# A change to a kernel

A Trainium2 kernel in Tile. Each change is traced through the code before it is run; then its result is given, and at the end why.

## The inputs

From the reference program:

~~~python
D_MODEL = 1024
BATCH = 1
SEQ = 512
DEPTH = 2
N_MIXERS = 2
RMS_EPS = 1e-6
GM_CHUNK = 128
GM_WIDTH = 2 * D_MODEL
GM_GROUPS = 8
GM_GROUP_DIM = GM_WIDTH // GM_GROUPS
RET_QK_DIM = 256
RET_HEADS = D_MODEL // RET_QK_DIM
RET_V_DIM = 2 * D_MODEL // RET_HEADS
RET_CHUNK = 128
ROPE_BASE = 10000.0
D_FF = 4 * D_MODEL
N_A = (DEPTH + 1) // 2
N_B = DEPTH // 2
kernel_name = "hybrid_gmlp_retention_trunk"
_drawn_inputs = setup_inputs
def setup_inputs(seed: int = 0) -> dict:
    key = jax.random.key(seed)
    ks = jax.random.split(key, 16)
    f32 = jnp.float32
    nrm = lambda k, shape, scale: jax.random.normal(k, shape, f32) * scale
    return {
        "x": nrm(ks[0], (BATCH, SEQ, D_MODEL), 1.0),
        "norm_mix_g": 1.0 + nrm(ks[1], (DEPTH, D_MODEL), 0.02),
        "norm_ffn_g": 1.0 + nrm(ks[2], (DEPTH, D_MODEL), 0.02),
        "a_w_in": nrm(ks[3], (N_A, D_MODEL, 2 * GM_WIDTH), D_MODEL ** -0.5),
        "a_b_in": nrm(ks[4], (N_A, 2 * GM_WIDTH), 0.02),
        "a_v_norm_g": 1.0 + nrm(ks[5], (N_A, GM_WIDTH), 0.02),
        "a_w_s": nrm(ks[6], (N_A, GM_GROUPS, GM_CHUNK, GM_CHUNK), GM_CHUNK ** -0.5),
        "a_b_s": 1.0 + nrm(ks[7], (N_A, GM_GROUPS, GM_CHUNK), 0.02),
        "a_w_out": nrm(ks[8], (N_A, GM_WIDTH, D_MODEL), GM_WIDTH ** -0.5),
        "b_w_in": nrm(ks[9], (N_B, D_MODEL, 2 * RET_HEADS * (RET_QK_DIM + RET_V_DIM)), D_MODEL ** -0.5),
        "b_head_norm_g": 1.0 + nrm(ks[10], (N_B, RET_HEADS * RET_V_DIM), 0.02),
        "b_w_out": nrm(ks[11], (N_B, RET_HEADS * RET_V_DIM, D_MODEL), (RET_HEADS * RET_V_DIM) ** -0.5),
        "mlp_w1": nrm(ks[12], (DEPTH, D_MODEL, D_FF), D_MODEL ** -0.5),
        "mlp_w2": nrm(ks[13], (DEPTH, D_FF, D_MODEL), D_FF ** -0.5),
        "final_norm_g": 1.0 + nrm(ks[14], (D_MODEL,), 0.02),
    }
def setup_inputs(seed=0):
    import zlib
    import numpy as np
    out = dict(_drawn_inputs(seed))
    spreads = {}
    factors = {'a_b_in': 2.947,
     'a_v_norm_g': 16.573,
     'a_b_s': 18.127,
     'b_head_norm_g': 147.601,
     'final_norm_g': 23.462,
     'norm_ffn_g': 4.578}
    for name, (base, spread) in spreads.items():
        noise = np.random.default_rng([zlib.crc32(name.encode()), seed]).standard_normal(out[name].shape)
        drawn = base * np.exp(spread * noise) if base else spread * noise
        out[name] = __import__('jax').numpy.asarray(drawn.astype(out[name].dtype))
    for name, factor in factors.items():
        out[name] = (out[name] * factor).astype(out[name].dtype)
    return out
~~~

## The kernel

This version passes the check below. Parts that the changes do not touch are left out, as marked.

~~~python
from contextlib import ExitStack
import numpy as np
import concourse.bass as bass
import concourse.tile as tile
from concourse import mybir
from concourse.masks import make_identity
from concourse._compat import with_exitstack
F32 = mybir.dt.float32
F32R = mybir.dt.float32r
I32 = mybir.dt.int32
AF = mybir.ActivationFunctionType
ALU = mybir.AluOpType
PSUM = bass.MemoryType.PSUM
P = 128
T = 512
D = 1024
KD = D // P
NT = T // P
FF = 4096
GW = 2048
H = 4
DK = 256
DV = 512
EPS = 1e-6
class Raw:
    def __init__(self, src, parts=1, adds=(), over=None):
# ... lines 27 to 32 stand in the diff
        return self.split >= self.uses and (self.next is None or self.next.free())
class Piece:
    def __init__(self, raw, view, shape, raws=(), make=None, over=None):
        self.raws, self.view, self.shape = [raw, *raws], view, shape
        self.make, self.over = make, over
        self.src = self.hi = self.lo = None
def pieces_f(w, rows, cols):
    out = []
    for c in range(cols[0], cols[1], 256):
        raw = Raw(w[rows[0] : rows[1], c : c + 256].rearrange("(k p) n -> p k n", p=P))
        for i in range(2):
            out.append(Piece(raw, (slice(None), slice(None), slice(i * P, (i + 1) * P)), [P, 8, P]))
    return out
def pieces_t(w, rows, cols, parts=1):
    out = []
    for r in range(rows[0], rows[1], 512):
        raw = Raw(w[r : r + 512, cols[0] : cols[1]].rearrange("(k p) n -> p k n", p=P), parts)
        for i in range(2):
            out.append(Piece(raw, (slice(None), slice(2 * i, 2 * i + 2), slice(None)), [P, 2, 512]))
    return out
def pieces_o(w, rows, cols):
    out = []
    for c in range(cols[0], cols[1], 512):
        raw = Raw(w[rows[0] : rows[1], c : c + 512].rearrange("(k p) n -> p k n", p=P))
        for i in range(2):
            out.append(Piece(raw, (slice(None), slice(None), slice(i * 256, (i + 1) * 256)), [P, 4, 256]))
    return out
@with_exitstack
def trunk(ctx, tc, x, norm_mix_g, norm_ffn_g, a_w_in, a_b_in, a_v_norm_g, a_w_s, a_b_s, a_w_out,
          b_w_in, b_head_norm_g, b_w_out, mlp_w1, mlp_w2, final_norm_g, trig, decay, out):
    nc = tc.nc
    ctx.enter_context(tc.manual_schedule())
    keep = ctx.enter_context(tc.tile_pool(name="keep", bufs=1))
    wts = ctx.enter_context(tc.tile_pool(name="wts", bufs=3))
    bigp = ctx.enter_context(tc.tile_pool(name="bigp", bufs=17))
    work = ctx.enter_context(tc.tile_pool(name="work", bufs=2))
    psum = ctx.enter_context(tc.tile_pool(name="psum", bufs=6, space=PSUM))
    LOOK = 3
    extra = []
    def big(shape, dt, name):
        return bigp.tile(shape, dt, tag="big", name=name)
    def tmp(name, tag, bufs=2):
        return work.tile([P, T], F32, tag=tag, name=name, bufs=bufs)
    def zt(name):
        return tmp(name, "z", 4)
    def acc(name):
        return psum.tile([P, 512], F32, tag="acc", name=name, bufs=6)
    def mis(name):
        return psum.tile([P, 512], F32, tag="mis", name=name, bufs=2)
    def f32(ap):
        return ap.bitcast(F32)
    ident = keep.tile([P, P], F32, name="ident")
    onesr = keep.tile([P, P], F32R, name="onesr")
    rows = keep.tile([P, P], F32, name="rows")
    rows2 = keep.tile([16, P], F32, name="rows2")
    gT = keep.tile([P, 80], F32, name="gT")
    wide = keep.tile([P, D], F32, name="wide")
    rbc, r2bc = wide[:, 0:T], wide[:, T:D]
    r4 = keep.tile([P, NT], F32, name="r4")
    ssqv = keep.tile([P, NT, 4], F32, name="ssqv")
    rs4 = keep.tile([P, NT], F32, name="rs4")
    ssf = keep.tile([P, NT, 2], F32, name="ssf")
    ms0 = keep.tile([P, NT], F32, name="ms0")
    mhalf = keep.tile([P, 2 * NT], F32, name="mhalf")
# ... lines 97 to 103 stand in the diff
    make_identity(nc, ident)
    nc.gpsimd.memset(rows, 1.0)
    nc.gpsimd.memset(mhalf, -0.5)
    nc.gpsimd.memset(mone, -1.0)
    nc.gpsimd.tensor_tensor(out=two, in0=ident[:, 0:64], in1=ident[:, 64:P], op=ALU.add)
    vecs = [
        norm_mix_g.rearrange("l (k p) -> (l k) p", p=P),
        norm_ffn_g.rearrange("l (k p) -> (l k) p", p=P),
        a_v_norm_g.rearrange("l (k p) -> (l k) p", p=P),
        b_head_norm_g.rearrange("l (k p) -> (l k) p", p=P),
        a_b_in[0:1, 0:GW].rearrange("l (k p) -> (l k) p", p=P),
    ]
    nc.scalar.dma_start(out=rows2, in_=vecs[0])
    nc.scalar.activation(ssqv[:, 0, :], mhalf[:, 0:NT], AF.Gelu_apprx_tanh)
    nc.scalar.copy(out=onesr, in_=rows)
    MIX, FFN, VG, HG, BU = 0, 16, 32, 48, 64
    order, steps, raws, pending = [], [], [], []
    may, hold = {"extra": True}, []
    pos = {"raw": 0, "piece": 0, "low": 0, "done": 0}
    def load_part(r):
        s = r.src.shape[1] // r.parts
        i = r.done
        nc.sync.dma_start(out=r.tile[:, i * s : (i + 1) * s, :], in_=r.src[:, i * s : (i + 1) * s, :])
        r.done += 1
    def place(r):
        a, shape, name = raws.index(r), [P] + list(r.src.shape[1:]), f"raw{raws.index(r)}"
        if r.next is not None:
            return big(shape, F32, name)
        used = [x.slot for x in raws[:a] if x.slot is not None and not x.free()]
        if used.count("own") < 2:
            r.slot = "own"
            return wts.tile(shape, F32, tag="raw", name=name, bufs=2)
        for i, t in enumerate(extra if r.extra else ()):
            if i not in used:
                r.slot = i
                return t.rearrange("p (a b) -> p a b", a=shape[1])
        return None
# ... lines 141 to 146 stand in the diff
                r.tile, r.done = r.over.tile, r.parts
            elif r.tile is None:
                t = place(r)
                if t is None:
                    return
                r.tile = t
            while r.done < r.parts:
                load_part(r)
            if hold is not None:
                hold.append(r)
            else:
                add_up(r)
            pos["raw"] += 1
    def add_up(r):
        for src in r.adds:
            nc.gpsimd.dma_start(out=r.tile, in_=src, accum_op=ALU.add)
    def release():
        nonlocal hold
        held, hold = hold, None
        for r in held:
            add_up(r)
    def prep_tiles(i):
        p = order[i]
        p.hi = wts.tile(p.shape, F32R, tag="wH", name=f"wH{i}", bufs=4)
        p.lo = wts.tile(p.shape, F32R, tag="wL", name=f"wL{i}", bufs=3)
    def prep(upto, low=None):
        low = upto if low is None else low
        while pos["piece"] < min(upto, len(order)):
            p = order[pos["piece"]]
# ... lines 176 to 194 left out
    def launch(g):
        if next(g, "end") != "end":
            pending.append(g)
    def advance():
        for g in list(pending):
            if next(g, "end") == "end":
                pending.remove(g)
# ... lines 202 to 217 left out
    def do(fn):
        step(lambda: fn())
    def mm3(ps, ah, al, bh, bl, start, stop, resumed=False):
        for i, (a, b) in enumerate(((ah, bh), (ah, bl), (al, bh))):
            nc.tensor.matmul(ps, lhsT=a, rhs=b, start=start and i == 0, stop=stop and i == 2, skip_group_check=resumed)
    state = {}
# ... lines 224 to 236 left out
    def squares(k, gcol):
# ... lines 238 to 240 left out
        else:
            sq = tmp(f"sq{gcol}_{k}", "sq")
            nc.scalar.activation(sq, xT[k], AF.Square)
            nc.gpsimd.tensor_tensor(out=state["ssq"], in0=state["ssq"], in1=sq, op=ALU.add)
    def rsqrt(dst, a, n):
        nc.gpsimd.tensor_tensor(out=dst, in0=a, in1=mhalf[:, 0:n], op=ALU.pow)
# ... lines 247 to 251 left out
    def split(src, name, low=nc.vector):
        tag = "uz" if src.shape[1] == T else "small"
        hi, lo = [work.tile(list(src.shape), F32R, tag=tag, name=f"{name}_{i}", bufs=2) for i in range(2)]
        nc.scalar.copy(out=hi, in_=src)
        low.tensor_tensor(out=lo, in0=src, in1=f32(hi), op=ALU.subtract)
        return hi, lo
    def stats(ssq, dst, scale, name, power=mhalf):
        hi, lo = split(ssq, f"st_{name}", nc.gpsimd)
        yield
        ps = mis(f"st_{name}")
        nc.tensor.matmul(ps, lhsT=onesr, rhs=hi, start=True, stop=False)
        nc.tensor.matmul(ps, lhsT=onesr, rhs=lo, start=False, stop=True)
        own = tmp(f"own_{name}", "uz")
        a = work.tile([P, NT], F32, tag="ms", name=f"ms_{name}", bufs=2)
# ... lines 266 to 272 left out
    def wide_stats(ssq, dst, scale, name):
        hi, lo = split(ssq, f"st_{name}", nc.gpsimd)
        yield
        ps = mis(f"st_{name}")
        nc.tensor.matmul(ps, lhsT=onesr, rhs=hi, start=True, stop=False)
        nc.tensor.matmul(ps, lhsT=onesr, rhs=lo, start=False, stop=True)
        own = tmp(f"own_{name}", "uz")
        a, r = [work.tile([P, 8], F32, tag=t, name=f"{t}_{name}", bufs=1) for t in ("wa", "wr")]
        mask = two.unsqueeze(1).broadcast_to([P, 8, 64])
        nc.vector.tensor_tensor(out=by_half(own), in0=by_half(ps), in1=mask, op=ALU.mult)
        nc.vector.tensor_reduce(out=a, in_=by_half(own), op=ALU.add, axis=mybir.AxisListType.X)
        nc.vector.tensor_scalar(out=a, in0=a, scalar1=scale, scalar2=EPS, op0=ALU.mult, op1=ALU.add)
        rsqrt(r, a, 8)
        yield
        part = work.tile([P, 8], F32R, tag="wp", name=f"wp_{name}", bufs=1)
        nc.scalar.copy(out=part, in_=r)
        nc.vector.tensor_sub(out=part[64:P, :], in0=r[64:P, :], in1=f32(part[64:P, :]))
        dg = work.tile([P, T], F32R, tag="uz", name=f"dg_{name}", bufs=2)
        nc.vector.tensor_tensor(out=by_half(dg), in0=mask, in1=f32(part).unsqueeze(2).broadcast_to([P, 8, 64]), op=ALU.mult)
        yield
        ps = mis(f"bc_{name}")
        nc.tensor.matmul(ps, lhsT=onesr, rhs=dg, start=True, stop=True)
        nc.scalar.copy(out=dst, in_=ps)
# ... lines 296 to 302 left out
        ps = mis(f"bc_{name}")
        nc.tensor.matmul(ps, lhsT=onesr, rhs=d[0], start=True, stop=False)
        nc.tensor.matmul(ps, lhsT=onesr, rhs=d[1], start=False, stop=True)
        nc.scalar.copy(out=dst, in_=ps)
# ... lines 307 to 322 left out
    def feat(p, bufs, evac, name, behind=None, bank=acc, first=False):
        def run(p):
            ps = bank(name)
            mm_f(p, ps, *bufs(), range(8), 7)
            advance()
            refill()
            if first:
                launch(evac(ps))
            if behind:
                behind()
            if not first:
                launch(evac(ps))
        step(run, p)
    def feat_late(p, q, bufs, evacs, name, cut, behind=None):
        def run(p, q):
# ... lines 338 to 344 left out
            if behind:
                behind()
            launch(evacs[0](pa))
            launch(evacs[1](pb))
        step(run, p, q)
    def tokens(plist, bufs, evac, name, behind=None, last=None, banks=(acc,) * 4):
        accs = {}
        behind = behind or {}
        def one(i):
            def run(p):
                if i == 0:
                    for n in range(NT):
                        accs[n] = banks[n](f"{name}_{n}")
                aH, aL = bufs()
                for n in range(NT):
                    s = slice(n * P, (n + 1) * P)
                    for k in range(2):
                        kk = 2 * i + k
                        mm3(accs[n], aH[kk][:, s], aL[kk][:, s], p.hi[:, k, :], p.lo[:, k, :], kk == 0, kk == 7)
                advance()
                refill()
                if i in behind:
                    behind[i]()
                if i == 3:
                    for n in range(NT):
                        launch(evac(n, accs[n]))
            return run
        for i, p in enumerate(plist[:2] if last else plist):
            step(one(i), p)
        if last:
            step(lambda *ps: last(bufs, accs, evac, *ps), *plist[2:])
# ... lines 376 to 384 stand in the diff
        t4 = Raw(part(1, 0), adds=[part(1, 0)], over=t2)
        wraws = [Raw(part(0, 0)), t1, Raw(part(1, 0)), t2, Raw(part(1, 1)), Raw(part(0, 1), adds=[part(1, 1)]), t4]
        pl = [[Piece(r, (slice(None), slice(2 * i, 2 * i + 2), slice(None)), [P, 2, 512]) for i in range(2)] for r in wraws]
        parts, banks = {}, {}
        BANK = "acbacda" if apart else "acbacaa"
        FIRST = (0, 1, 2, 5) if apart else (0, 1, 2)
        OUT = [[((0, 0), ALU.add)], [((1, 1), ALU.add)], [((0, 0), ALU.add)], [((0, 1), ALU.subtract)], [((0, 1), ALU.add)],
               [((1, 1), ALU.subtract)], [((1, 0), ALU.add)]]
# ... lines 393 to 401 stand in the diff
        def one(s, i):
            then = dict(zip(plan, plan[1:])).get(s)
            def run(p):
                bk = BANK[s]
                if i == 0 and s in FIRST:
                    banks[bk] = [acc(f"sm{name}{bk}{t}") for t in range(2)]
                for t in range(2):
                    for k in range(2):
                        kk = 2 * i + k
                        mm3(banks[bk][t], *parts[s](kk, t), p.hi[:, k, :], p.lo[:, k, :], s in FIRST and kk == 0, kk == 3, True)
                advance()
                refill()
                if i == 0 and then is not None:
                    form(then)
                if (s, i) in behind:
                    behind[s, i]()
# ... lines 418 to 429 stand in the diff
        def ending(p, q):
            (m, n), op = OUT[plan[-1]][0]
            for t in range(2):
                bk = banks[BANK[plan[-1]]][t]
# ... lines 434 to 441 stand in the diff
                parts[s] = a(s)
        turns = [lambda s=s: [step(one(s, i), pl[s][i]) for i in range(2)] for s in plan]
        if last:
            turns[-1] = lambda: step(ending, *pl[plan[-1]])
        return t1, form, turns
    lo_t, hi_t = slice(0, T // 2), slice(T // 2, T)
    def half(v):
        return v.rearrange("p (k t) -> p k t", t=T // 2)
    def side_split(sp):
        return lambda k, t: tuple(sp[:, j, k, t * P : (t + 1) * P] for j in range(2))
    def side_acts(b, name):
        sums = {}
        def block(h, ts, c):
            return aF[b + h][:, 2 * c : 2 * c + 2, ts]
        def src(s, c):
            if s in (0, 2, 6):
                return block(*((0, lo_t), None, (1, lo_t), None, None, None, (1, hi_t))[s], c)
            if s == 1:
                sums["s", c] = half(tmp(f"sa{name}{c}", "uz"))
                nc.vector.tensor_sub(out=sums["s", c], in0=block(0, hi_t, c), in1=block(1, hi_t, c))
            elif s == 3:
                nc.vector.tensor_sub(out=sums["s", c], in0=sums["s", c], in1=block(0, lo_t, c))
            elif s == 4:
                nc.vector.tensor_add(out=sums["s", c], in0=sums["s", c], in1=block(1, lo_t, c))
            else:
                sums["d", c] = half(tmp(f"sd{name}{c}", "sq"))
                nc.vector.tensor_sub(out=sums["d", c], in0=block(0, lo_t, c), in1=block(0, hi_t, c))
                return sums["d", c]
            return sums["s", c]
        def make(s):
            sp = big([P, 2, 4, T // 2], F32R, f"sp{name}{s}")
            vs = []
            for c in range(2):
                vs.append(src(s, c))
                nc.scalar.copy(out=sp[:, 0, 2 * c : 2 * c + 2, :], in_=vs[c])
            for c in range(2):
                hi, lo = (sp[:, j, 2 * c : 2 * c + 2, :] for j in range(2))
                nc.vector.tensor_sub(out=lo, in0=vs[c], in1=f32(hi))
            return side_split(sp)
        return make
    def side_h(gcol, name):
        sums = {}
        def g(k):
            return gT[:, gcol + k : gcol + k + 1]
        def scaled(c, k0, ts):
# ... lines 487 to 495 left out
        def make(s):
            if s in (0, 2, 6):
                k0, t0 = ((0, 0), None, (4, 0), None, None, None, (4, 2))[s]
# ... lines 499 to 502 left out
            vs = []
# ... lines 504 to 517 left out
            for c in range(2):
                hi, lo = (sp[:, j, 2 * c : 2 * c + 2, :] for j in range(2))
# ... lines 520 to 526 left out
    v_raw, gu, yH, yL, bx = {}, {}, {}, {}, {}
# ... lines 528 to 541 left out
        ps = mis(f"g_t{lo}")
# ... lines 543 to 545 left out
        ps = (mis, acc)[k // 2 % 2](f"xt{k}")
# ... lines 547 to 569 left out
    def evac_v(j):
        def ev(n, ps):
            if n == 0:
                v_raw[j] = big([P, NT, 512], F32, f"v{j}")
            z, v = zt(f"vz{j}_{n}"), v_raw[j][:, n, :]
            nc.vector.scalar_tensor_tensor(out=z, in0=ps, scalar=r4[:, n : n + 1], in1=bx[j], op0=ALU.mult, op1=ALU.add)
            nc.scalar.activation(v, z, AF.Gelu_apprx_tanh)
            for _ in range(2 + n if j == 0 else 0):
                yield
            nc.scalar.activation(z, v, AF.Square, accum_out=ssqv[:, n, j : j + 1])
# ... lines 580 to 587 left out
        s = work.tile([P, NT], F32, tag="ms", name="ssv", bufs=2)
# ... lines 589 to 597 left out
    def evac_u(f):
        def ev(ps):
            j, c = f // 4, f % 4
            if c == 0:
                gu[j] = big([P, 4, T], F32, f"gu{j}")
            while "rbc" not in state:
                yield
            z = zt(f"uz{f}")
            nc.vector.tensor_mul(z, ps, rbc)
            nc.scalar.activation(gu[j][:, c, :], z, AF.Gelu_apprx_tanh, bias=gT[:, BU + f : BU + f + 1])
        return ev
    def gate(f):
        j, c, g = f // 4, f % 4, f // 2
        ps = mis(f"sg{f}")
        for n in range(NT):
            nc.tensor.matmul(ps[:, n * P : (n + 1) * P], lhsT=v_raw[j][:, n, c * P : (c + 1) * P], rhs=bx["ws"][:, 1, g, :], start=True, stop=True)
        def gen():
            if c == 0:
                yH[j] = big([P, 4, T], F32R, f"yH{j}")
                yL[j] = big([P, 4, T], F32R, f"yL{j}")
            s = zt(f"sg{f}")
            nc.vector.scalar_tensor_tensor(
                out=s.rearrange("p (n t) -> p n t", t=P),
                in0=ps.rearrange("p (n t) -> p n t", t=P),
                scalar=gT[:, VG + f : VG + f + 1],
                in1=bx["bs"][:, g : g + 1, :].broadcast_to([P, NT, P]),
                op0=ALU.mult,
                op1=ALU.add,
            )
            nc.gpsimd.tensor_tensor(out=s, in0=s, in1=gu[j][:, c, :], op=ALU.mult)
            yield
            nc.scalar.copy(out=yH[j][:, c, :], in_=s)
            yield
            nc.vector.tensor_sub(out=yL[j][:, c, :], in0=s, in1=f32(yH[j][:, c, :]))
        launch(gen())
    def evac_x(gcol=None, scaled=False):
        def ev(i, ps):
            if scaled:
                t = tmp(f"xs{i}", "uz")
                nc.vector.tensor_mul(t, ps, r2bc)
                nc.vector.tensor_add(xT[i], xT[i], t)
            else:
                nc.vector.tensor_add(xT[i], xT[i], ps)
            if gcol is not None:
                norm_chunk(i, gcol)
        return ev
    def out_piece(p, i, h, name, gcol=None, between=None, behind=None, act=None, bank=acc, scaled=False):
        ev = evac_x(gcol, scaled)
        hi, lo = act or (yH, yL)
        def run(p):
            for t in range(2):
                ps = bank(f"{name}{h}_{i}{t}")
                mm_o(p, t, ps, hi[h], lo[h])
                if t == 1:
                    advance()
                    refill()
                    if behind:
                        behind()
                elif between:
                    between()
                ev(2 * i + t, ps)
        step(run, p)
    def nxt(g, times=1):
        return lambda: [next(g, None) for _ in range(times)]
# ... lines 662 to 721 left out
        fresh.update((n, m) for n in range(2) for m in range(2))
# ... lines 723 to 739 left out
    for what in "puupupuupupupup":
# ... lines 741 to 775 left out
    aH, aL, aF, tok = {}, {}, {}, {}
    def evac_n(l, q, i):
        def ev(ps):
            b = 2 * q + i // 4
            if i % 4 == 0:
                aF[b] = big([P, 4, T], F32, f"aF{l}{q}_{i}")
            a = aF[b][:, i % 4, :]
            if l == 1:
                nc.scalar.activation(a, ps, AF.Relu)
                nc.scalar.activation(a, a, AF.Square)
                return iter(())
            return evac_0(ps, a, i)
# ... lines 788 to 801 left out
    def split_a(l, i):
# ... lines 803 to 806 left out
        h, lo, a = aH[b][:, i % 4, :], aL[b][:, i % 4, :], aF[b][:, i % 4, :]
        nc.scalar.copy(out=h, in_=a)
# ... lines 809 to 811 left out
    def dense(l, hooks):
        pl = pieces_f(mlp_w1[l], (0, D), (0, 1024))
# ... lines 814 to 817 left out
        for q in range(3 if l == 0 else 2):
            pl = pieces_f(mlp_w1[l], (0, D), (1024 * (q + 1), 1024 * (q + 2)))
            _, form, products = seven(mlp_w2[l], 1024 * q, 0, side_acts(2 * q, f"{l}{q}"), tok, f"{l}{q}", (0, 1, 2, 3, 5, 4, 6) if q == 2 else range(7), scaled=l == 1)
            do(lambda f=form: f(0))
            i = j = 0
            for what in "upupupupuupuupp" if q == 2 else "upupupupupupupu":
# ... lines 824 to 828 left out
                else:
                    feat(pl[i], hs, evac_n(l, q + 1, i), f"up{l}{q + 1}_{i}", bank=mis)
                    i += 1
                    if q == 2 and i == 8:
                        do(lambda: [split_a(l, i) for i in range(2)])
        if l == 0:
            do(lambda: extra.clear())
    def got_rbc(l, g):
        next(g, None)
        state["rbc", l] = True
    nrm_f0 = norm("ffn0")
    def tok0():
        for c in range(2):
            tok[c] = big([P, NT, 512], F32, f"ytok{c}")
        fresh.update((n, m) for n in range(2) for m in range(2))
    def down_last(gcol, ahead):
        pl = pieces_f(mlp_w2[0], (3072, 4096), (0, D))
        ev = evac_x(gcol)
        def back(i):
            ps = mis(f"yt{i}")
            for n in range(NT):
                nc.tensor.transpose(ps[:, n * P : (n + 1) * P], tok[i // 4][:, n, (i % 4) * P : (i % 4 + 1) * P], ident)
            nc.vector.tensor_add(xT[i], xT[i], ps)
        def evac(i):
            return lambda ps: (ev(i, ps), iter(()))[1]
        feat_late(pl[0], pl[1], last_acts, (evac(0), evac(1)), "dn0", 4, lambda: (back(0), back(1)))
        for i in range(2, 8):
            feat(pl[i], last_acts, evac(i), f"dn0_{i}", lambda i=i: back(i))
            if i in ahead:
                ahead[i]()
    do(tok0)
    dense(0, {2: nxt(nrm_f0), 3: nxt(nrm_f0), 4: nxt(nrm_f0), 5: lambda: got_rbc(0, nrm_f0)})
# ... lines 861 to 892 stand in the diff
            yield
        m = [zt(f"m{h}{which}{i}") for i in range(4)]
        nc.vector.tensor_mul(m[0], pa, cos)
        nc.vector.tensor_mul(m[3], pa, sin)
        nc.vector.tensor_mul(m[1], pb, sin)
        nc.vector.tensor_mul(m[2], pb, cos)
        nc.gpsimd.tensor_tensor(out=m[0], in0=m[0], in1=m[1], op=ALU.subtract)
        nc.gpsimd.tensor_tensor(out=m[2], in0=m[2], in1=m[3], op=ALU.add)
        yield
        if h == 0:
            yield
        for i, mm in ((0, m[0]), (1, m[2])):
# ... lines 905 to 911 stand in the diff
            pl = pieces_f(bw, (0, D), (c0, c0 + DK))
            got = []
            def evac(ps, which=which, got=got):
                got.append(ps)
# ... lines 916 to 935 stand in the diff
        qh, ql = qk[h]
        n = T - j * P
        ps = mis(f"sc{h}{j}")
        js, iss = slice(j * P, (j + 1) * P), slice(j * P, T)
        for d in range(2):
            mm3(ps[:, :n], qh[:, 2 + d, js], ql[:, 2 + d, js], qh[:, d, iss], ql[:, d, iss], d == 0, d == 1)
# ... lines 942 to 1065 stand in the diff
            tok[c] = big([P, NT, 512], F32, f"xtok{c}")
        ps = mis(f"tt{c}{n}")
        for k in range(4):
            nc.tensor.transpose(ps[:, k * P : (k + 1) * P], xT[4 * c + k][:, n * P : (n + 1) * P], ident)
        nc.scalar.copy(out=tok[c][:, n, :], in_=ps)
    nrm_f1 = norm_squares("ffn1")
    def half_done(n, c):
        xv = tok[c][:, n, :]
        nc.scalar.activation(tmp(f"fsq{c}{n}", "sq"), xv, AF.Square, accum_out=ssf[:, n, c : c + 1])
        nc.vector.tensor_scalar(out=ms0[:, n : n + 1], in0=ssf[:, n, c : c + 1], scalar1=1.0 / D, scalar2=EPS, op0=ALU.mult, op1=ALU.add)
        nc.gpsimd.tensor_tensor(out=xv, in0=xv, in1=wide[:, 512 * c : 512 * (c + 1)], op=ALU.mult)
    fin = {}
    def total(n, c):
        nc.scalar.activation(tmp(f"fsq{c}{n}", "sq"), tok[c][:, n, :], AF.Square, accum_out=ssf[:, n, c : c + 1])
    def root(n, c):
        a, y = [work.tile([P, 1], F32, tag=f"f{i}", name=f"f{i}_{n}", bufs=2) for i in "ay"]
        nc.vector.scalar_tensor_tensor(out=a, in0=ssf[:, n, c : c + 1], scalar=1.0 / D, in1=ms0[:, n : n + 1], op0=ALU.mult, op1=ALU.add)
        rsqrt(y, a, 1)
        fin[n] = y
    def way_out(n, c):
        for i in (0, 1) if c is None else (c, 1 - c):
            cols, o = slice(512 * i, 512 * (i + 1)), zt(f"out{i}{n}")
            if i == c:
                nc.vector.scalar_tensor_tensor(out=o, in0=tok[i][:, n, :], scalar=fin[n], in1=wide[:, cols], op0=ALU.mult, op1=ALU.mult)
            else:
                nc.scalar.activation(o, tok[i][:, n, :], AF.Copy, scale=fin[n])
            (nc.sync if i == c or c is None else nc.scalar).dma_start(out=out[0, n * P : (n + 1) * P, cols], in_=o)
    def first_out():
        prep(len(order))
# ... lines 1095 to 1119 left out
    pl = pieces_f(mlp_w1[1], (0, D), (3072, 4096))
    hooks2, hooks3 = {}, {}
    _, form2, prod2 = seven(mlp_w2[1], 2048, 0, side_acts(4, "12"), tok, "12", (0, 1, 2, 3, 5, 4, 6), hooks2, scaled=True)
# ... lines 1123 to 1132 left out
    left = {"p": list(prod2), "P": list(prod3)}
    for what in "upupuupuupuuppPpPPPPPP":
# ... lines 1135 to 1146 left out
        raws[0].tile = raws[0].tile or place(raws[0])
# ... lines 1148 to 1160 left out
        for _ in range(n):
# ... lines 1162 to 1168 left out
    for fn, ps in steps:
# ... lines 1170 to 1176 left out
def _tables():
# ... lines 1178 to 1182 left out
    trig = np.stack([np.cos(ang).T, np.sin(ang).T], axis=1).astype(f)
    lg = np.log((f(1.0) - f(2.0) ** (f(-5.0) - np.arange(H, dtype=f))).astype(f)).astype(np.float64)
    diff = np.arange(T)[None, :] - np.arange(P)[:, None]
    dec = np.where(diff[None] >= 0, np.exp(lg[:, None, None] * np.maximum(diff, 0)[None]), 0.0)
    dec = (dec * DK**-0.5).astype(f).transpose(1, 0, 2)
    return np.ascontiguousarray(trig), np.ascontiguousarray(dec)
def kernel(**inputs):
# ... lines 1190 to 1194 left out
    trig, dec = _tables()
    given = [(n, inputs[n]) for n in _INS] + [("trig", trig), ("decay", dec)]
    for name, a in given:
        a = np.ascontiguousarray(a)
        arrays[f"in_{name}_dram"] = a
        args.append(nc.dram_tensor(f"in_{name}_dram", a.shape, mybir.dt.from_np(a.dtype), kind="ExternalInput").ap())
    for i, (shape, dtype) in enumerate(_OUTS):
        dt = mybir.dt.from_np(np.dtype(dtype))
        args.append(nc.dram_tensor(f"out_{i}_dram", shape, dt, kind="ExternalOutput").ap())
# ... lines 1204 to 1208 left out
~~~

## The check

Each version is built for the chip and then run in the instruction-level simulator with its race detector on. The run must end, and the outputs must be finite and agree with the reference within bounds. A version can fail by a data race, a semaphore race, a deadlock, NaN or inf, wrong values, a read of memory that it has not written, or a refusal by the build. The simulator fills memory that was never written with NaN and refuses most reads of bytes that still belong to an earlier tile. Tile gives a tile its slot at its first write; tiles of one tag take their slots in the order in which the code first writes them, while other ready work may be reordered; a deadlock over slots is found when the kernel is built.

## Change 1, to the kernel above

~~~diff
--- before.py
+++ after.py
@@ -27,6 +27,7 @@
         self.src, self.parts, self.tile, self.done = src, parts, None, 0
         self.adds, self.over, self.next, self.slot, self.split, self.uses = adds, over, None, None, 0, 0
         self.extra = True
+        self.after = 0
         if over is not None:
             over.next = self
     def free(self):
@@ -97,7 +98,10 @@
     two = keep.tile([P, 64], F32, name="two")
     mone = keep.tile([P, NT], F32, name="mone")
     r2s = keep.tile([P, 2, NT], F32, name="r2s")
-    keep.tile([P, 264], F32, name="fill")
+    ssh = keep.tile([P, H, NT], F32, name="ssh")
+    msh = keep.tile([P, H, NT], F32, name="msh")
+    rh = keep.tile([P, H, NT], F32, name="rh")
+    keep.tile([P, 216], F32, name="fill")
     xT2 = [big([P, 4, T], F32, f"xT{b}") for b in range(2)]
     xT = [xT2[k // 4][:, k % 4, :] for k in range(KD)]
     hH, hL = [None] * KD, [None] * KD
@@ -141,6 +145,8 @@
     def load_raws():
         while pos["raw"] < len(raws):
             r = raws[pos["raw"]]
+            if pos["done"] < r.after:
+                return
             if r.over is not None:
                 if r.over.split < r.over.uses:
                     return
@@ -376,9 +382,9 @@
     def hs():
         return hH, hL
     fresh = set()
-    def seven(w, row, col, a, dst, name, plan=range(7), behind={}, after={}, last=None, apart=False, scaled=False):
+    def seven(w, row, col, a, dst, name, plan=range(7), behind={}, after={}, last=None, apart=False, scaled=False, swap=False):
         def part(i, j):
-            r, c = row + 512 * i, col + 512 * j
+            r, c = row + 512 * i, col + 512 * (1 - j if swap else j)
             return w[r : r + 512, c : c + 512].rearrange("(k p) n -> p k n", p=P)
         t1 = Raw(part(0, 0), adds=[part(0, 1)])
         t2 = Raw(part(1, 1), adds=[part(1, 1)], over=t1)
@@ -393,9 +399,12 @@
         if apart:
             OUT[3].append(((1, 1), ALU.subtract))
             OUT[5].append(((1, 0), ALU.add))
-        def add_to(v, m, op, bank):
-            if scaled:
-                sign = op == ALU.subtract
+        def add_to(m, n, t, op, bank):
+            m, n = 2 * m + t, 1 - n if swap else n
+            v, sign = dst[n][:, m, :], op == ALU.subtract
+            if (n, m // 2) in fresh:
+                nc.scalar.activation(v, bank, AF.Copy, scale=-1.0 if sign else 1.0)
+            elif scaled:
                 nc.vector.scalar_tensor_tensor(out=v, in0=bank, scalar=r2s[:, int(sign), m : m + 1], in1=v, op0=ALU.mult, op1=ALU.add)
             else:
                 nc.vector.tensor_tensor(out=v, in0=v, in1=bank, op=op)
@@ -418,12 +427,8 @@
                 if i == 1:
                     for (m, n), op in OUT[s]:
                         for t in range(2):
-                            v = dst[n][:, 2 * m + t, :]
-                            if (n, m) in fresh:
-                                nc.scalar.activation(v, banks[bk][t], AF.Copy, scale=1.0 if op == ALU.add else -1.0)
-                            else:
-                                add_to(v, 2 * m + t, op, banks[bk][t])
-                        fresh.discard((n, m))
+                            add_to(m, n, t, op, banks[bk][t])
+                        fresh.discard((1 - n if swap else n, m))
                     if s in after:
                         after[s]()
             return run
@@ -434,8 +439,7 @@
                 for kk in range(4):
                     r = (p, q)[kk // 2]
                     mm3(bk, *parts[plan[-1]](kk, t), r.hi[:, kk % 2, :], r.lo[:, kk % 2, :], False, kk == 3, True)
-                v = dst[n][:, 2 * m + t, :]
-                add_to(v, 2 * m + t, op, bk)
+                add_to(m, n, t, op, bk)
                 last(t)
         def form(s):
             if s not in parts:
@@ -861,32 +865,65 @@
     do(flush)
     bw = b_w_in[0]
     QW, KW, VW, GWT = 0, H * DK, 2 * H * DK, 2 * H * DK + H * DV
-    vF, hooks = {}, {}
-    t1, form_v, vprod = seven(bw, 0, VW, side_h(MIX + 8, "v"), vF, "v", range(7), hooks)
-    down_last(MIX + 8, {4: lambda: raws.append(t1)})
+    POFF = [0, 512, 896, 1152]
+    tab, qk, vv, pp = {}, {}, {}, {}
+    class Lazy(dict):
+        def __init__(self, name):
+            self.name = name
+        def __missing__(self, n):
+            self[n] = big([P, NT, DV], F32, f"{self.name}{n}")
+            return self[n]
+    vF, gF = [Lazy("vF0"), Lazy("vF2")], [Lazy("gF0"), Lazy("gF2")]
+    def kept(make):
+        made = {}
+        def a(s):
+            if s not in made:
+                made[s] = make(s)
+            return made[s]
+        return a
+    def side_f(name):
+        hF = {}
+        sums = side_acts(8, name)
+        def whole(b):
+            aF[8 + b] = hF[b] = big([P, 4, T], F32, f"hF{b}")
+            for i in range(4):
+                nc.vector.tensor_add(out=hF[b][:, i, :], in0=f32(hH[4 * b + i]), in1=f32(hL[4 * b + i]))
+        def make(s):
+            if s in (0, 2, 6):
+                k0, t0 = {0: (0, 0), 2: (4, 0), 6: (4, 2)}[s]
+                return lambda k, t: tuple(v[k0 + k][:, (t0 + t) * P : (t0 + t + 1) * P] for v in (hH, hL))
+            return sums(s)
+        return whole, make
+    def twofold(c, dst, side, name, plan, hooks, swap=False):
+        return seven(bw, 0, c, side, dst, name, plan, hooks, swap=swap)
+    PLAN_G = (1, 4, 0, 3, 5, 2, 6)
+    hooksV, hooksG = [{}, {}], [{}, {}]
+    whole, make_f = side_f("x")
+    sides = [kept(side_h(MIX + 8, "v")), kept(make_f)]
+    tV, form_v, prodV = zip(*[twofold(VW + 1024 * i, vF[i], sides[i], "vw"[i], range(7), hooksV[i]) for i in range(2)])
+    tG, form_g, prodG = zip(*[twofold(GWT + 1024 * i, gF[i], sides[i], "gj"[i], PLAN_G, hooksG[i], True) for i in range(2)])
+    down_last(MIX + 8, {4: lambda: raws.append(tV[0])})
     nrm1 = norm("mix1", True)
-    tab, qk, vv, pp, oo, gt = {}, {}, {}, {}, {}, {}
-    POFF = [0, 512, 896, 1152]
-    def load_b():
-        tab["t"] = big([P, 4, T], F32, "tab")
-        tab["raw"] = [zt(f"trg{i}") for i in range(2)]
-        for i in range(2):
-            nc.sync.dma_start(out=tab["raw"][i], in_=trig[:, i, :])
-        load_decay(0)
+    def values(h):
+        return vF[h // 2][h % 2]
+    def gates(h):
+        return gF[h // 2][h % 2]
     def load_decay(h):
-        nc.sync.dma_start(out=tab["t"][:, 2:4, :], in_=decay[:, h : h + 2, :])
-    def trig_scaled():
-        for i in range(2):
-            nc.vector.tensor_mul(tab["t"][:, i, :], tab["raw"][i], rbc)
+        tab[h] = tmp(f"dec{h}", "ssq", 1)
+        nc.sync.dma_start(out=tab[h], in_=decay[:, h, :])
     def split_v(h, ns):
         if 0 in ns:
             vv[h] = [big([P, NT, DV], F32R, f"vv{n}{h}") for n in "HL"]
         for n in ns:
-            hi, lo, v = vv[h][0][:, n, :], vv[h][1][:, n, :], vF[h][:, n, :]
+            hi, lo, v = vv[h][0][:, n, :], vv[h][1][:, n, :], values(h)[:, n, :]
             nc.scalar.activation(hi, v, AF.Copy, scale=r4[:, n : n + 1])
             nc.vector.scalar_tensor_tensor(out=lo, in0=v, scalar=r4[:, n : n + 1], in1=f32(hi), op0=ALU.mult, op1=ALU.subtract)
+    def silu(h, ns):
+        for n in ns:
+            g = gates(h)[:, n, :]
+            nc.scalar.activation(g, g, AF.Silu, scale=r4[:, n : n + 1])
     def rope(h, which, pa, pb):
-        cos, sin = tab["t"][:, 0, :], tab["t"][:, 1, :]
+        cos, sin = rbc, r2bc
         if which == 0:
             qk[h] = (big([P, 4, T], F32R, f"qkH{h}"), big([P, 4, T], F32R, f"qkL{h}"))
         while "tab" not in state:
@@ -905,7 +942,7 @@
             hi, lo = qk[h][0][:, 2 * which + i, :], qk[h][1][:, 2 * which + i, :]
             nc.scalar.copy(out=hi, in_=mm)
             nc.vector.tensor_sub(out=lo, in0=mm, in1=f32(hi))
-    def qk_pieces(h, behind, banks=acc):
+    def qk_pieces(h, behind={}, banks=(acc, mis)):
         out = []
         for which in range(2):
             c0 = (QW, KW)[which] + h * DK
@@ -916,20 +953,8 @@
                 return rope(h, which, *got) if len(got) == 2 else iter(())
             for i in range(2):
                 n = 2 * which + i
-                out.append(lambda p=pl[i], evac=evac, n=n, bank=(acc, banks)[which]: feat(p, hs, evac, f"qk{h}{n}", behind.get(n), bank, h > 0))
+                out.append(lambda p=pl[i], evac=evac, n=n, bank=banks[which]: feat(p, hs, evac, f"qk{h}{n}", behind.get(n), bank, h > 0))
         return out
-    def qk_unit(h, behind={}):
-        for p in qk_pieces(h, behind):
-            p()
-    def evac_vv(h):
-        def ev(n, ps):
-            if n == 0:
-                vv[h] = (big([P, NT, DV], F32R, f"vvH{h}"), big([P, NT, DV], F32R, f"vvL{h}"))
-            hi, lo = vv[h][0][:, n, :], vv[h][1][:, n, :]
-            nc.scalar.activation(hi, ps, AF.Copy, scale=r4[:, n : n + 1])
-            nc.vector.scalar_tensor_tensor(out=lo, in0=ps, scalar=r4[:, n : n + 1], in1=f32(hi), op0=ALU.mult, op1=ALU.subtract)
-            return iter(())
-        return ev
     def scores(h, j):
         if j == 0:
             pp[h] = (big([P, 1280], F32R, f"pH{h}"), big([P, 1280], F32R, f"pL{h}"))
@@ -942,124 +967,98 @@
         def gen():
             pm = tmp(f"pm{h}{j}", "sq")
             hi, lo = pp[h][0][:, POFF[j] : POFF[j] + n], pp[h][1][:, POFF[j] : POFF[j] + n]
-            nc.vector.tensor_mul(pm[:, :n], ps[:, :n], tab["t"][:, 2 + h % 2, :n])
+            nc.vector.tensor_mul(pm[:, :n], ps[:, :n], tab[h][:, :n])
             nc.scalar.copy(out=hi, in_=pm[:, :n])
             yield
             nc.vector.tensor_sub(out=lo, in0=pm[:, :n], in1=f32(hi))
+            if j == NT - 1 and h + 1 < H:
+                load_decay(h + 1)
         launch(gen())
-    def av(h, c):
-        if c == 0:
-            oo[h] = gt[h] if h < 3 else big([P, 4, T], F32, f"o{h}")
+    def av(h, n):
         vhi, vlo = vv[h]
         ph, pl = pp[h]
-        ps = mis(f"av{h}{c}")
-        cs = slice(c * P, (c + 1) * P)
-        for j in range(NT):
-            s = slice(POFF[j], POFF[j] + T - j * P)
-            mm3(ps[:, j * P :], vhi[:, j, cs], vlo[:, j, cs], ph[:, s], pl[:, s], j == 0, j == NT - 1)
+        ps = mis(f"av{h}{n}")
+        for j in range(n + 1):
+            s = slice(POFF[j] + (n - j) * P, POFF[j] + (n - j + 1) * P)
+            mm3(ps, ph[:, s], pl[:, s], vhi[:, j, :], vlo[:, j, :], j == 0, j == n)
         def gen():
-            o = oo[h][:, c, :]
-            if c == 0:
-                state["ssqh"] = tmp(f"ssqh{h}", "ssq", 1)
-                nc.scalar.activation(state["ssqh"], ps, AF.Square)
-            else:
-                sq = tmp(f"sqh{h}{c}", "sq")
-                nc.scalar.activation(sq, ps, AF.Square)
-                nc.gpsimd.tensor_tensor(out=state["ssqh"], in0=state["ssqh"], in1=sq, op=ALU.add)
-            gain = gT[:, HG + 4 * h + c : HG + 4 * h + c + 1]
-            if h < 3:
-                nc.vector.scalar_tensor_tensor(out=o, in0=ps, scalar=gain, in1=o, op0=ALU.mult, op1=ALU.mult)
-                return
-            nc.scalar.activation(o, ps, AF.Copy, scale=gain)
+            y, ss, ms, r = gates(h)[:, n, :], ssh[:, h, n : n + 1], msh[:, h, n : n + 1], rh[:, h, n : n + 1]
+            nc.scalar.activation(tmp(f"sqh{h}{n}", "sq"), ps, AF.Square, accum_out=ss)
+            nc.vector.tensor_tensor(out=y, in0=ps, in1=y, op=ALU.mult)
             yield
-            yield
-            nc.vector.tensor_mul(o, o, gt[h][:, c, :])
+            nc.vector.tensor_scalar(out=ms, in0=ss, scalar1=1.0 / DV, scalar2=EPS, op0=ALU.mult, op1=ALU.add)
+            rsqrt(r, ms, 1)
+            nc.scalar.activation(y, y, AF.Copy, scale=r)
         launch(gen())
-    def head_norm(h):
-        yield from wide_stats(state["ssqh"], r2bc, 1.0 / DV, f"h{h}")
-    def make_y(h, cs):
-        if 0 in cs:
+    def turned(h, c):
+        if c == 0:
             yH[h] = big([P, 4, T], F32R, f"ryH{h}")
             yL[h] = big([P, 4, T], F32R, f"ryL{h}")
-        def gen():
-            for c in cs:
-                nc.vector.tensor_mul(oo[h][:, c, :], oo[h][:, c, :], r2bc)
-                nc.scalar.copy(out=yH[h][:, c, :], in_=oo[h][:, c, :])
-            for c in cs:
-                nc.vector.tensor_sub(out=yL[h][:, c, :], in0=oo[h][:, c, :], in1=f32(yH[h][:, c, :]))
-            return
-            yield
-        launch(gen())
-    def evac_g(h, c):
-        def ev(ps):
-            if c == 0:
-                gt[h] = big([P, 4, T], F32, f"gt{h}")
-            z = zt(f"gz{h}{c}")
-            nc.vector.tensor_mul(z, ps, rbc)
-            nc.scalar.activation(gt[h][:, c, :], z, AF.Silu)
-            return iter(())
-        return ev
-    def v_unit(h, behind=None):
-        tokens(pieces_t(bw, (0, D), (VW + h * DV, VW + (h + 1) * DV)), hs, evac_vv(h), f"vv{h}", behind)
-    def g_pieces(h, behind={}, banks=(acc,) * 4):
-        pl = pieces_f(bw, (0, D), (GWT + h * DV, GWT + (h + 1) * DV))
-        return [lambda i=i: feat(pl[i], hs, evac_g(h, i), f"g{h}_{i}", behind.get(i), banks[i]) for i in range(4)]
-    def g_unit(h, behind):
-        for p in g_pieces(h, behind):
-            p()
-    def o_unit(h, gcol=None, behind=None):
-        behind = behind or {}
+        ps = mis(f"yt{h}{c}")
+        for n in range(NT):
+            nc.tensor.transpose(ps[:, n * P : (n + 1) * P], gates(h)[:, n, c * P : (c + 1) * P], ident)
+        g = gT[:, HG + 4 * h + c : HG + 4 * h + c + 1]
+        hi, lo = yH[h][:, c, :], yL[h][:, c, :]
+        nc.scalar.activation(hi, ps, AF.Copy, scale=g)
+        nc.vector.scalar_tensor_tensor(out=lo, in0=ps, scalar=g, in1=f32(hi), op0=ALU.mult, op1=ALU.subtract)
+    def o_pieces(h, behind={}, gcol=None):
         pl = pieces_o(b_w_out[0], (h * DV, (h + 1) * DV), (0, D))
-        for i in range(4):
-            out_piece(pl[i], i, h, "ro", gcol, between=behind.get((i, 0)), behind=behind.get(i))
-    def each(fn, h):
-        return {i: (lambda i=i: fn(h, i)) for i in range(4)}
-    def finish_head(h):
-        g = head_norm(h)
-        return {0: nxt(g, 3), (2, 0): nxt(g), 2: lambda: make_y(h, (0, 1)), 3: lambda: make_y(h, (2, 3))}
-    def both(*fns):
+        return [lambda i=i: out_piece(pl[i], i, h, "ro", gcol, between=behind.get((i, 0)), behind=behind.get(i)) for i in range(4)]
+    def seq(*fns):
         return lambda: [f() for f in fns]
-    def with_scores(h, of):
-        hn, sc = head_norm(of), each(scores, h)
-        fin = {0: nxt(hn), 1: nxt(hn, 2), 2: both(nxt(hn), lambda: make_y(of, (0, 1))), 3: lambda: make_y(of, (2, 3))}
-        return {i: both(sc[i], fin[i]) for i in range(4)}
+    def some(fn, h, ns):
+        return lambda: [(advance(), fn(h, n)) for n in ns]
+    def anew():
+        fresh.update((n, m) for n in range(2) for m in range(2))
     def begin_values():
-        extra.extend(big([P, 2048], F32, f"morev{i}") for i in range(2))
-        fresh.update((n, m) for n in range(2) for m in range(2))
-        for n in range(2):
-            vF[n] = big([P, NT, DV], F32, f"vF{n}")
-        load_b()
-        form_v(0)
+        anew()
+        tab["raw"] = [zt(f"trg{i}") for i in range(2)]
+        for i in range(2):
+            nc.sync.dma_start(out=tab["raw"][i], in_=trig[:, i, :])
+        form_v[0](0)
     def norm_ready():
         next(nrm1, None)
-        trig_scaled()
+        nc.vector.tensor_mul(r2bc, tab["raw"][1], rbc)
+        nc.vector.tensor_mul(rbc, tab["raw"][0], rbc)
         state["tab"] = True
-    hooks.update({(0, 0): nxt(nrm1), (1, 0): norm_ready})
+        load_decay(0)
+    def take(what, **of):
+        left = {k: list(v) for k, v in of.items()}
+        for w in what:
+            left[w].pop(0)()
+    hooksV[0].update({(0, 0): nxt(nrm1), (1, 0): norm_ready})
     do(begin_values)
-    turns = qk_pieces(0, {0: nxt(nrm1, 2)}, mis) + g_pieces(0, banks=(acc, mis) * 2)
-    vprod[0]()
-    turns[0]()
-    for p, t in zip(vprod[1:], turns[1:]):
-        t()
-        p()
-    turns[7]()
-    may["extra"] = False
-    do(lambda: extra.clear())
-    sc = each(scores, 0)
-    qk_unit(1, {0: both(sc[0], lambda: split_v(0, range(4))), 1: sc[1], 2: sc[2], 3: sc[3]})
-    g_unit(1, each(av, 0))
-    vs = with_scores(1, 0)
-    v_unit(2, {0: vs[0], 1: both(vs[1], lambda: split_v(1, (0, 1))), 2: both(lambda: split_v(1, (2, 3)), vs[2]), 3: vs[3]})
-    do(lambda: load_decay(2))
-    g_unit(2, each(av, 1))
-    o_unit(0, behind=finish_head(1))
-    qk_unit(2)
-    o_unit(1, behind=each(scores, 2))
-    qk_unit(3, each(av, 2))
-    v_unit(3, with_scores(3, 2))
-    g_unit(3, each(av, 3))
-    o_unit(2, behind=finish_head(3))
-    o_unit(H - 1, gcol=FFN + 8)
+    take("vqvqvqvqvvv", v=prodV[0], q=qk_pieces(0, {0: nxt(nrm1, 2)}, (mis, mis)))
+    do(lambda: (extra.clear(), anew(), form_g[0](1)))
+    raws.append(tG[0])
+    hooksG[0].update({
+        (4, 0): some(scores, 0, (0,)), (4, 1): some(scores, 0, (1,)), (0, 0): some(scores, 0, (2,)), (0, 1): some(scores, 0, (3,)),
+        (3, 0): lambda: split_v(0, (0, 1)), (3, 1): lambda: split_v(0, (2, 3)),
+        (2, 0): lambda: silu(0, range(4)),
+        (2, 1): some(av, 0, (0, 1)), (6, 0): some(av, 0, (2,)), (6, 1): some(av, 0, (3,)),
+    })
+    take("gggqgqgqgqg", g=prodG[0], q=qk_pieces(1))
+    take("qqqq", q=qk_pieces(2, {0: some(scores, 1, (0, 1)), 1: seq(some(scores, 1, (2, 3)), lambda: split_v(1, (0, 1))),
+                                 2: seq(some(turned, 0, (0, 1)), lambda: (split_v(1, (2, 3)), silu(1, (0, 1)))), 3: seq(some(turned, 0, (2, 3)), lambda: silu(1, (2, 3)))}, (acc, acc)))
+    take("oooo", o=o_pieces(0, {0: some(av, 1, (0, 1)), 1: some(av, 1, (2,)), 2: seq(some(av, 1, (3,)), lambda: whole(0)), 3: lambda: whole(1)}))
+    raws.append(tV[1])
+    tV[1].after = len(order) - 2
+    do(lambda: (anew(), form_v[1](0)))
+    hooksV[1].update({(0, 0): some(turned, 1, (0, 1)), (0, 1): some(turned, 1, (2, 3))})
+    take("vovovoovvvv", v=prodV[1], o=o_pieces(1))
+    do(lambda: (anew(), form_g[1](1)))
+    raws.append(tG[1])
+    hooksG[1].update({
+        (4, 0): some(scores, 2, (0,)), (4, 1): some(scores, 2, (1,)), (0, 0): some(scores, 2, (2,)), (0, 1): some(scores, 2, (3,)),
+        (3, 0): lambda: split_v(2, (0, 1)), (3, 1): lambda: split_v(2, (2, 3)),
+        (2, 0): lambda: silu(2, range(4)),
+        (2, 1): some(av, 2, (0, 1)), (6, 0): some(av, 2, (2,)), (6, 1): some(av, 2, (3,)),
+    })
+    take("gggqgqgqqgg", g=prodG[1], q=qk_pieces(3))
+    do(lambda: (some(scores, 3, range(4))(), split_v(3, range(4)), silu(3, range(4))))
+    do(lambda: some(turned, 2, range(4))())
+    take("oooo", o=o_pieces(2, {0: some(av, 3, (0, 1)), 1: some(av, 3, (2, 3)), 2: some(turned, 3, (0, 1)), 3: some(turned, 3, (2, 3))}))
+    take("oooo", o=o_pieces(3, {}, FFN + 8))
     may["extra"] = True
     def to_tokens(c, n):
         if n == 0:
~~~

### Trace

1. Hunks in order.
 - `Raw.after`, and a gate in `load_raws`: when a weight block may load.
 - `keep`: `ssh`, `msh`, `rh` at 64 B each; `fill` goes from 264 to 216 floats.
 - `seven`: `swap` exchanges column halves in `part` and in the destination; `add_to` takes over the `fresh` test.
 - Attention: `vF`/`gF` become lazy big tiles, `side_f` and `kept` reuse split operands, and the trig tables move into `rbc`/`r2bc`.
 - Decay moves to tag `ssq`; `av` becomes token-major; `turned` transposes through `mis`.
 - The schedule is rewritten with `take`. The `morev` extras, `head_norm`, `make_y`, `g_unit` and `v_unit` go.

2. Space in `keep`. Three times 64 B is 192 B; `fill` shrinks by 48 floats, 192 B. The sum is unchanged.

3. `swap` and `fresh`. `part` reads column block `1 - j`, and `add_to` writes `dst[1 - n]`, so the product is permuted on both sides. `add_to` forms `m = 2*m + t` and tests `(n, m // 2)`, which is the original row half. The discard `(1 - n if swap else n, m)` runs after both t. For `PLAN_G` the first touches are s=1 on (1,1), s=4 on (0,1), s=0 on (0,0) and s=6 on (1,0), all adds. Each tile is overwritten before it is accumulated, so no unwritten memory is read.

4. Is `PLAN_G = (1,4,0,3,5,2,6)` legal for banks? `BANK` is "acbacaa". Bank c opens at s=1 and s=4 continues it. Bank a opens at 0 and continues 3, 5, 6. Bank b opens at 2. Within each bank the order matches range(7). Weights: t2 lies over t1 (3 after 1) and t4 over t2 (6 after 3). The chain is kept.

5. `side_acts` builds s=3 and s=4 in place on `sums["s", c]`, and order 1,4,3 would break that. But `kept` returns tiles made during V, whose plan is range(7), so G only reuses them. This closes on `if s not in made`.

6. Gate completion. Destination 0 receives n=1: s=1, 4, 3, 5. `silu(0, ...)` sits at (2,0), after s=5. `av(0)` begins at (2,1). `split_v(0)` at (3,*) follows all of V. Head 1 gets `silu` in the four q steps, before `av(1)`. Head 3 gets it in a `do` after G1.

7. `take` counts: "vqvqvqvqvvv" has 7 v and 4 q; "gggqgqgqgqg" 7 and 4; "vovovoovvvv" 7 and 4; "gggqgqgqqgg" 7 and 4. No pop from an empty list.

8. Trig and decay. `norm_ready` advances `nrm1`, writes `r2bc = sin*rbc`, then `rbc = cos*rbc`; sine is taken before `rbc` is overwritten. The gates now use `r4`, not `rbc`. The rope of head 0 waits on `"tab"`. `load_decay(0)` takes the one `ssq` slot after the norm's sum has been consumed by its first stages. `load_decay(h+1)` is issued after the last `tensor_mul` on `tab[h]`, and `scores(h+1, 0)` comes several advances later.

9. `av` indices. For n=0: `s = 0:128`, j=0. For n=2, j=1: 512+128 = 640:768, which is tokens 256..383 of block 1. For n=3, j=3: 1152:1280. The output is [128,512] fp32, one bank. The multiply has one PSUM input (`in0=ps`) and one in SBUF; the Trainium skill's PSUM page allows VectorE at most one from PSUM. `accum_out=ss` writes `ssh` before `tensor_scalar` reads it, and the gain comes later in `turned`. The normalisation has the same value as before.

10. `turned` reads all four token tiles of `gates(h)`. For head 3, `av(3,(2,3))` launches at piece 1; piece 2 runs `advance()` before its `behind`, and `some` advances again, so the scaling by `r` is in place. For heads 0, 1 and 2 whole steps or advances lie between.

11. `mis` slots, two. V0: q0 holds one from its step until q1, while `nrm1` uses the other. `stats` and `bc` read their bank in the same stage as printed; lines 266 to 272 are left out. At q1 both are held and the rope reads both on launch. G0: q2 holds one; `av` 0 and 1 go through the other, and each `gen` reads `ps` twice before its yield. Then q3 reads both. Three are never live at once.

12. `acc` slots, six. In G0, c frees after s=4; then a (2), q0 and q1 (2), b (2) total at most 6, even if all were live together. V1: a, c and one or two o banks fit, and b is evacuated before o2.

13. Big slots, 17. G0 at (4,0): xT 2, h 4, sp3/4/5 3, vF 2, qk0 2, tG 1, gF 1, pp 2 = 17, with sp1 already read for the last time. At (0,1): xT 2, h 4, sp 2, vF 2, qk0 2, tG 1, gF 2, pp 2 = 17. At (3,0) qk0 is gone and vv0 adds 2: 17. After q1: sp 1, vF 1, qk1 2, again 17. In the q steps of head 2, `turned(0)` brings it to 17. It fits throughout, on the assumption of one big tile per side form in the left-out side_h lines.

14. V1 is tighter. At s=2: xT 2, h 4, qk2 2, hF 2, tV 1, sp 2, yH/yL 2, vF 2 = 17. `tG[1]` has no `after`; could its load come at o2, the 18th tile? It needs t4 placed first, so the s=3 pieces are already prepared. The load would then wait for yH/yL[1], released by the matmuls of o piece 3. Those need weights already prepared, an acc bank, and vector adds to xT. None depends on `tG[1]`, and the blocked queues (sync, then the GpSimd add) carry nothing that piece needs. It is a delay, not a cycle.

15. `tV[1].after = len(order) - 2` holds the block until two pieces from the end of o(0), with at most 16 live then. Its first pieces come later. The preparation lines are left out.

16. uz: `sums["s", c]` holds both slots from form(1) to form(4) in V1. The o pieces there are unscaled, so they do not take uz. z: the trig tiles are done at `norm_ready`, before the first rope takes four.

17. Weighing. No fault follows from printed lines. The riskiest new access is the reuse of the 17 big slots around V1 and G1; the o(1) matmuls, independent of `tG[1]`, close it. The residual risk is a slot cycle through left-out lines. The forecast is that the check passes.

Verdict before the run: it passes the check (chance of passing: 73 in 100).

### Result

The version passed the check.

## Why change 1 passed

A near version deadlocked:

~~~text
DeadlockException: Deadlock detected!
Tile raw91_5777 (needed by I-5778, InstDMACopy from kernel.py::129) is waiting for a slot of tag 'raw' of pool 'wts' (bufs=2); all of that tag's slots are held by raw88_5541, raw89_5646.
Tile ryL0_5727 (needed by I-5734, InstTensorScalarPtr from kernel.py::1000) is waiting for a slot of tag 'big' of pool 'bigp' (bufs=17); all of that tag's slots are held by gF00_5072, gF01_5191, hH0_4283, hH4_4415, hL0_4284, hL4_4416, pH1_5593, pL1_5594, qkH2_5651, qkL2_5652, raw90_5648, ryH0_5726, vF01_4699, vvH1_5688, vvL1_5689, xT0_91, xT1_92.
[cut]
~~~

From that version to this one:

~~~diff
--- before.py
+++ after.py
@@ -28,4 +28,5 @@
         self.adds, self.over, self.next, self.slot, self.split, self.uses = adds, over, None, None, 0, 0
         self.extra = True
+        self.after = 0
         if over is not None:
             over.next = self
@@ -145,4 +146,6 @@
         while pos["raw"] < len(raws):
             r = raws[pos["raw"]]
+            if pos["done"] < r.after:
+                return
             if r.over is not None:
                 if r.over.split < r.over.uses:
@@ -1040,4 +1043,5 @@
     take("oooo", o=o_pieces(0, {0: some(av, 1, (0, 1)), 1: some(av, 1, (2,)), 2: seq(some(av, 1, (3,)), lambda: whole(0)), 3: lambda: whole(1)}))
     raws.append(tV[1])
+    tV[1].after = len(order) - 2
     do(lambda: (anew(), form_v[1](0)))
     hooksV[1].update({(0, 0): some(turned, 1, (0, 1)), (0, 1): some(turned, 1, (2, 3))})
~~~

The easiest place to break is the run of head-2 query and key steps, where `turned(0, ...)` first writes `ryH0` and `ryL0`. Even without the next weight block, the live "big" tiles are xT 2, h 4, gF 2, pp of head 1 2, qk of head 2 2, vF01 1, vv of head 1 2 and ry of head 0 2: exactly `bufs=17`.

`tV[1]` has a successor through `over=t1`, so `place` takes it from the same pool by `return big(shape, F32, name)`. The near version loaded it as soon as `load_raws` reached it. Its message lists these holders with `raw90` and without `ryL0`, which waits as the eighteenth. `turned` cannot finish without it, so `gF00` is not released, and the output products of head 0 cannot run. That `raw88` and `raw89` are those products' weights, so that `raw91` waits as a consequence, is likely.

`tV[1].after = len(order) - 2` with `if pos["done"] < r.after: return` keeps `raw90` out until late in the head-0 output pieces, after vF01 and gF00 are gone: 15 tiles before `av(1, 3)` finishes, so the block fits.

The deciding rule, a tag with all slots held makes the next first write wait, stands in the message; the counts come from the code.

On a chip. No chip run of this version is shown, and a pass in the simulator leaves that open.

The trace in hindsight. The forecast was right. Step 13 decided it: its "`turned(0)` brings it to 17" recounts to 17 without the `tV[1]` block, and step 15 named the gate that keeps that block out. The two were not joined, and step 17 placed the greatest risk at V1 and G1 instead of at this point. Step 13 assumed what the left-out side_h lines allocate, and step 15 rested on left-out lines for how `pos["done"]` advances. The pass settles the open slot doubts of steps 13 to 15 for the build.

To carry over. When a weight block is drawn from the same pool as the activations, count the pool from the earliest moment the prefetch can place that block, through every later first write while the block is held, not only at its first use. Where the count without the block is already at `bufs` at any point in that span, look for the line that holds the load back.
